# Reordering the layer-B input cuts on the Vector engine, explicit cut indices for its waits, and extra filler matmuls on the Tensor engine at start-up

A Trainium2 kernel in raw Bass, reviewed for correctness before it was run.

## The reference

~~~python
import math
import jax, jax.numpy as jnp
from jax import lax
import numpy as np
D_MODEL = 1024
BATCH = 1
SEQ = 256
DEPTH = 2
N_HEADS = 16
HEAD_DIM = D_MODEL // N_HEADS
N_A_LAYERS = DEPTH // 2
N_B_LAYERS = DEPTH - N_A_LAYERS
Q_BLOCK = 128
DILATED_GROUPS = ((128, 1), (512, 4), (2048, 16))
N_GROUPS = len(DILATED_GROUPS)
NUM_BUCKETS = 32
MAX_DISTANCE = 2048
D_FF = -(-8 * D_MODEL // (3 * 256)) * 256
RMS_EPS = 1e-6
NEG_INF = -1e30
kernel_name = "yoco_stickbreak_dilated_hybrid"
def rms_norm(x, g):
    xf = x.astype(jnp.float32)
    y = xf * lax.rsqrt(jnp.mean(xf * xf, axis=-1, keepdims=True) + RMS_EPS)
    return (y * g.astype(jnp.float32)).astype(x.dtype)
def swiglu(x, w_gate_up, w_down):
    gate, up = jnp.split(x @ w_gate_up, 2, axis=-1)
    return (jax.nn.silu(gate) * up) @ w_down
def stick_breaking_attention(q, k, v):
    b, h, s, dh = q.shape
    nb = s // Q_BLOCK
    scale = dh ** -0.5
    kf = k.astype(jnp.float32)
    vf = v.astype(jnp.float32)
    qb = q.reshape(b, h, nb, Q_BLOCK, dh).transpose(2, 0, 1, 3, 4)
    key_pos = jnp.arange(s)
    def one_block(args):
        q_blk, j = args
        z = jnp.einsum('bhqd,bhkd->bhqk', q_blk.astype(jnp.float32), kf) * scale
        q_pos = j * Q_BLOCK + jnp.arange(Q_BLOCK)
        strict = key_pos[None, :] < q_pos[:, None]
        log_stay = jnp.where(strict, jax.nn.log_sigmoid(-z), 0.0)
        after = jnp.concatenate([log_stay[..., 1:], jnp.zeros_like(log_stay[..., :1])], axis=-1)
        log_a = jax.nn.log_sigmoid(z) + lax.cumsum(after, axis=3, reverse=True)
        a = jnp.where(strict, jnp.exp(log_a), 0.0)
        return jnp.einsum('bhqk,bhkd->bhqd', a, vf)
    out = lax.map(one_block, (qb, jnp.arange(nb)))
    return out.transpose(1, 2, 0, 3, 4).reshape(b, h, s, dh).astype(q.dtype)
def mixer_a(xn, w_qkv, w_o):
    b, s, _ = xn.shape
    qkv = (xn @ w_qkv).reshape(b, s, 3, N_HEADS, HEAD_DIM)
    q = qkv[:, :, 0].transpose(0, 2, 1, 3)
    k = qkv[:, :, 1].transpose(0, 2, 1, 3)
    v = qkv[:, :, 2].transpose(0, 2, 1, 3)
    o = stick_breaking_attention(q, k, v)
    return o.transpose(0, 2, 1, 3).reshape(b, s, D_MODEL) @ w_o
def to_strided_blocks(t, dilation):
    b, s, h, dh = t.shape
    L = s // dilation
    nb = -(-L // Q_BLOCK)
    t = t.reshape(b, L, dilation, h, dh).transpose(0, 2, 3, 1, 4)
    t = jnp.pad(t, ((0, 0), (0, 0), (0, 0), (0, nb * Q_BLOCK - L), (0, 0)))
    return t.reshape(b, dilation, h, nb, Q_BLOCK, dh)
def banded_keys(kb):
    prev = jnp.concatenate([jnp.zeros_like(kb[:, :, :, :1]), kb[:, :, :, :-1]], axis=3)
    return jnp.concatenate([prev, kb], axis=4)
def from_strided_blocks(t, s):
    b, d, h, nb, blk = t.shape[:5]
    rest = t.shape[5:]
    L = s // d
    t = t.reshape((b, d, h, nb * blk) + rest)[:, :, :, :L]
    t = jnp.moveaxis(t, 3, 1)
    return t.reshape((b, s, h) + rest)
def relative_bucket(distance):
    max_exact = NUM_BUCKETS // 2
    n = jnp.maximum(distance, 0)
    large = max_exact + (jnp.log(jnp.maximum(n, 1).astype(jnp.float32) / max_exact)
                         / math.log(MAX_DISTANCE / max_exact)
                         * (NUM_BUCKETS - max_exact)).astype(jnp.int32)
    large = jnp.minimum(large, NUM_BUCKETS - 1)
    return jnp.where(n < max_exact, n, large)
def dilated_group_attention(qb, kk, vv, rel_bias, window, dilation):
    nb = qb.shape[3]
    w_sub = window // dilation
    scale = HEAD_DIM ** -0.5
    i = jnp.arange(Q_BLOCK)[:, None]
    m = jnp.arange(2 * Q_BLOCK)[None, :]
    rel = Q_BLOCK + i - m
    band = (rel >= 0) & (rel <= w_sub)
    blk = jnp.arange(nb)[:, None, None]
    valid = band[None] & (blk * Q_BLOCK - Q_BLOCK + m[None] >= 0)
    bias = rel_bias[relative_bucket(rel * dilation)]
    bias = jnp.transpose(bias, (2, 0, 1))[:, None].astype(jnp.float32)
    s = jnp.einsum('brhnqd,brhnkd->brhnqk', qb.astype(jnp.float32), kk.astype(jnp.float32)) * scale + bias
    s = jnp.where(valid, s, NEG_INF)
    lse = jax.nn.logsumexp(s, axis=-1)
    p = jnp.exp(s - lse[..., None])
    o = jnp.einsum('brhnqk,brhnkd->brhnqd', p, vv.astype(jnp.float32))
    return o, lse
def shared_kv_from(x, g_kv, w_kv):
    b, s, _ = x.shape
    kv = (rms_norm(x, g_kv) @ w_kv).reshape(b, s, N_GROUPS, 2, N_HEADS, HEAD_DIM)
    out = []
    for g, (_, dilation) in enumerate(DILATED_GROUPS):
        out.append(banded_keys(to_strided_blocks(kv[:, :, g, 0], dilation)))
        out.append(banded_keys(to_strided_blocks(kv[:, :, g, 1], dilation)))
    return out
def mixer_b(xn, shared_kv, w_q, w_o, rel_bias):
    b, s, _ = xn.shape
    q = (xn @ w_q).reshape(b, s, N_GROUPS, N_HEADS, HEAD_DIM)
    outs, lses = [], []
    for g, (window, dilation) in enumerate(DILATED_GROUPS):
        qb = to_strided_blocks(q[:, :, g], dilation)
        o, lse = dilated_group_attention(qb, shared_kv[2 * g], shared_kv[2 * g + 1], rel_bias, window, dilation)
        outs.append(from_strided_blocks(o, s))
        lses.append(from_strided_blocks(lse, s))
    o = jnp.stack(outs, axis=0)
    lse = jnp.stack(lses, axis=0)
    wts = jax.nn.softmax(lse, axis=0)
    o = jnp.sum(wts[..., None] * o, axis=0)
    return o.reshape(b, s, D_MODEL).astype(xn.dtype) @ w_o
def setup_inputs(seed: int = 0) -> dict:
    key = jax.random.key(seed)
    ks = jax.random.split(key, 12)
    f32 = jnp.float32
    d = D_MODEL
    x = jax.random.normal(ks[0], (BATCH, SEQ, d), f32)
    norm_gains = 1.0 + 0.1 * jax.random.normal(ks[1], (DEPTH, 4, d), f32)
    w_qkv_a = jax.random.normal(ks[2], (N_A_LAYERS, d, 3 * d), f32) * d ** -0.5
    w_o_a = jax.random.normal(ks[3], (N_A_LAYERS, d, d), f32) * d ** -0.5
    g_kv = 1.0 + 0.1 * jax.random.normal(ks[4], (d,), f32)
    w_kv_b = jax.random.normal(ks[5], (d, N_GROUPS * 2 * d), f32) * d ** -0.5
    w_q_b = jax.random.normal(ks[6], (N_B_LAYERS, d, N_GROUPS * d), f32) * d ** -0.5
    w_o_b = jax.random.normal(ks[7], (N_B_LAYERS, d, d), f32) * d ** -0.5
    rel_bias = 0.5 * jax.random.normal(ks[8], (NUM_BUCKETS, N_HEADS), f32)
    w_gate_up = jax.random.normal(ks[9], (DEPTH, d, 2 * D_FF), f32) * d ** -0.5
    w_down = jax.random.normal(ks[10], (DEPTH, D_FF, d), f32) * D_FF ** -0.5
    return {"x": x, "norm_gains": norm_gains, "w_qkv_a": w_qkv_a, "w_o_a": w_o_a,
            "g_kv": g_kv, "w_kv_b": w_kv_b, "w_q_b": w_q_b, "w_o_b": w_o_b,
            "rel_bias": rel_bias, "w_gate_up": w_gate_up, "w_down": w_down}
def reference(x, norm_gains, w_qkv_a, w_o_a, g_kv, w_kv_b, w_q_b, w_o_b, rel_bias, w_gate_up, w_down):
    shared_kv = None
    for layer in range(DEPTH):
        g = norm_gains[layer]
        h = rms_norm(x, g[0])
        if layer < N_A_LAYERS:
            h = mixer_a(h, w_qkv_a[layer], w_o_a[layer])
        else:
            if layer == N_A_LAYERS:
                shared_kv = shared_kv_from(x, g_kv, w_kv_b)
            j = layer - N_A_LAYERS
            h = mixer_b(h, shared_kv, w_q_b[j], w_o_b[j], rel_bias)
        x = x + rms_norm(h, g[1])
        h = swiglu(rms_norm(x, g[2]), w_gate_up[layer], w_down[layer])
        x = x + rms_norm(h, g[3])
    return x
_drawn_inputs = setup_inputs
def setup_inputs(seed=0):
    import zlib
    import numpy as np
    out = dict(_drawn_inputs(seed))
    spreads = {}
    factors = {}
    for name, (base, spread) in spreads.items():
        noise = np.random.default_rng([zlib.crc32(name.encode()), seed]).standard_normal(out[name].shape)
        drawn = base * np.exp(spread * noise) if base else spread * noise
        out[name] = __import__('jax').numpy.asarray(drawn.astype(out[name].dtype))
    for name, factor in factors.items():
        out[name] = (out[name] * factor).astype(out[name].dtype)
    return out
~~~

## The kernel before

This version passed the check below.

Parts that the change does not touch are left out, as marked.

~~~python
import math
import numpy as np
import concourse.bass as bass
from concourse import mybir
from contextlib import ExitStack
D = 1024
SEQ = 256
P = 128
NT = SEQ // P
KT = D // P
NH = 16
DH = D // NH
PAIRS = NH // 2
FF = 2816
FC = 256
STEPS = FF // FC
GROUPS = ((128, 1), (512, 4), (2048, 16))
NG = len(GROUPS)
BUCKETS = 32
MAX_DISTANCE = 2048
EPS = 1e-6
SCALE = DH ** -0.5
OUTSIDE = -1e30
LOWEST = -3e38
HALF = D // 2
UNIT = 2048
RAW = 3
CUT = 6
WORK = 6784
# ... lines 30 to 35 left out
UNITS = FB0 + 3 * STEPS
# ... lines 37 to 54 left out
def build(nc, x, norm_gains, w_qkv_a, w_o_a, g_kv, w_kv_b, w_q_b, w_o_b, rel_bias, w_gate_up, w_down,
          square, mask, select, out):
    F32, F32R, BF16 = mybir.dt.float32, mybir.dt.float32r, mybir.dt.bfloat16
    ACT, ALU = mybir.ActivationFunctionType, mybir.AluOpType
# ... lines 59 to 68 left out
    bias_rows = nc.dram_tensor("bias_rows", [NH, 3 * P], F32, kind="Internal").ap()
    with ExitStack() as ctx:
        def sb(name, shape, dt=F32):
            return ctx.enter_context(nc.sbuf_tensor(name, shape, dt))
        def sem(name):
            return ctx.enter_context(nc.semaphore(name))
        bands = nc.dram_tensor("bands", [NH, P, 2 * P], F32, kind="Internal").ap()
        ROWS_TO_BANDS = bass.AP(bias_rows.tensor, bias_rows.offset + (P - 1), [[3 * P, NH], [-1, P], [1, 2 * P]])
# ... lines 77 to 79 left out
        xt = sb("xt", [P, 2, KT, SEQ], F32R)
        xkv = sb("xkv", [P, 2, KT, SEQ], F32R)
        ot = sb("ot", [P, 2, KT, SEQ], F32R)
        xn = sb("xn", [P, NT, D])
# ... lines 84 to 87 left out
        rows = sb("rows", [P, SEQ])
        ob = sb("ob", [P, NT, P])
        stat = sb("stat", [P, 48])
        expo = sb("expo", [P, 1])
        work = sb("work", [P, WORK])
        end = [0]
        def carve(n, at=None):
            end[0] = (end[0] if at is None else at) + n
            assert end[0] <= WORK
            return work[:, end[0] - n:end[0]]
# ... lines 98 to 102 left out
        WA = 3 * P
# ... lines 104 to 110 left out
        ell, spl, arg, wts = (carve(2 * WA).rearrange("p (h n) -> p h n", h=2) for _ in range(4))
        in_xkv = [xkv[:, n, :, :].rearrange("p k s -> p (k s)") for n in range(2)]
        spl_cut = [v[:, 0:2 * WA].rearrange("p (h n) -> p h n", h=2) for v in in_xkv]
        later_r, ones_r = (v[:, 2 * WA:2 * WA + P] for v in in_xkv)
# ... lines 115 to 132 left out
        ps = ctx.enter_context(nc.psum_tensor("ps", [P, 8 * 512], F32))
# ... lines 134 to 150 left out
        x_made, delta_made, xsq_made, hsq_made, xrs_made, hrs_made, mean_made = (sem(n) for n in (
            "x_made", "delta_made", "xsq_made", "hsq_made", "xrs_made", "hrs_made", "mean_made"))
        xt_done, xt_hi, xt_made, diag_made, rows_done, rows_made = (sem(n) for n in (
            "xt_done", "xt_hi", "xt_made", "diag_made", "rows_done", "rows_made"))
        acc_done = sem("acc_done")
        ot_hi, ot_made = sem("ot_hi"), sem("ot_made")
# ... lines 157 to 168 left out
        def size(s):
            return KT * P if s < WOA0 else 4 * NG * P if B0 <= s < WOB0 else UNIT
        def parts(s):
            if B0 <= s < WOB0:
                return NG
            first = FA0 if s < B0 else FB0
            n = s - first
            is_down = n >= 2 and (n - 2) % 3 == 2 or n == 3 * STEPS - 1
            return 1 if n < 0 or is_down else 2
        def arrived(s):
            return 16 * sum(parts(u) for u in range(s % RAW, s + 1, RAW))
        def hidden_at(i):
            return slice(2, 4) if i == STEPS - 1 else slice(0, 2)
        @block.sync
        def _(sp):
            def load(s, j, shape, src):
                dst = raw[:, s % RAW, 0:size(s)]
                if s >= RAW:
                    sp.wait_ge(lo_made, j * 6 + (s - RAW + 1))
                d, n = shape(dst), parts(s)
                for c in range(n):
                    sp.dma_start(d[:, :, c, :] if n > 1 else d, src[:, :, c, :] if n > 1 else src
                                 ).then_inc(landed[s % RAW], 16)
            def pair_a(p, j):
# ... lines 193 to 195 left out
            def pair_b(p, j):
                for n, c in enumerate((2, 0, 1) if p == 0 else (0, 1, 2)):
                    for half in range(2):
                        k4, cols = slice(4 * half, 4 * half + 4), ds(j * P + p * P, P)
                        load(B0 + 6 * p + 2 * n + half, j,
                             lambda r: r.rearrange("p (k g n) -> p k g n", k=4, g=NG),
                             q_dram[:, k4, :, cols] if c == 0 else kv_dram[:, c - 1, k4, :, cols])
            def gate_up(l, s, i, j):
                for half in range(2):
# ... lines 205 to 245 left out
        def _(pool):
            means = [0]
            def root(dst, src, made, more=0.0):
                pool.tensor_scalar(dst, src, more, EPS, ALU.add, ALU.add).then_inc(mean_made, 1)
                means[0] += 1
                pool.wait_ge(mean_made, means[0])
                pool.tensor_tensor(dst, dst, expo[:, :], ALU.pow).then_inc(made, 1)
            def stats(b):
                def output(t):
# ... lines 255 to 260 left out
                for n, part in enumerate(order):
                    part(n % 2 if b in (1, 3) else n // 2)
            def load_post(row):
                pool.dma_start(post, row.broadcast_to([P, D])).then_inc(post_in, 16)
# ... lines 265 to 305 left out
        def _(act):
# ... lines 307 to 312 left out
            def square_h(b, t, last, xs=1):
                for half in range(2):
                    if t == 0:
                        act.wait_ge(acc_done, 2 * b + 1)
                        if b >= 1:
                            act.wait_ge(xsq_made, NT * b + NT)
                    else:
                        act.wait_ge(*((acc_done, 2 * b + 2) if half == 0 else (w_used, last + 1)))
                        act.wait_ge(*((xsq_made, NT * (b + 1) + 1) if xs else (hsq_made, 2 * NT * b + 1 + half)))
                    cols = slice(HALF * half, HALF * half + HALF)
                    act.activation(squares[:, cols], ps[:, D * t + HALF * half:D * t + HALF * half + HALF], ACT.Square,
                                   scale=D ** -0.5, accum_out=h_sq[half](b, t)).then_inc(hsq_made, 1)
            def square_x(b, t):
                act.wait_ge(hsq_made, 2 * (NT * b + (1 if b == 1 else t)) + 2)
                if b == 1 and t == 1:
                    act.wait_ge(xsq_made, NT * (b + 1) + 1)
                act.wait_ge(x_made, 2 * (NT * b + t) + 2)
                act.activation(squares, xn[:, t, :], ACT.Square, scale=D ** -0.5, accum_out=x_sq(b + 1, t)
                               ).then_inc(xsq_made, 1)
            def cut_x(n, t, first_bank, dst, gain, after=None):
                for k in range(KT):
                    if k % 4 == 0 and after is not None:
                        act.wait_ge(xt_made, after + k + 4)
                    if k % 4 == 0:
                        act.wait_ge(xt_done, 4 * n + 2 * t + k // 4 + 1)
                    act.activation(dst[:, 0, k, P * t:P * t + P], bank(first_bank + k // 4, P * (k % 4), P), ACT.Copy,
                                   scale=gains[:, KT * gain + k:KT * gain + k + 1]).then_inc(xt_hi, 1)
            def boundary(b, last, gain):
                act.preload_act_table(ACT.Silu)
                square_h(b, 0, last)
                hi(last + 3)
                cut_x(b + 1, 0, 6, xt, gain)
                square_x(b, 0)
                square_h(b, 1, last)
                hi(last + 4)
                cut_x(b + 1, 1, 0, xt, gain)
                square_x(b, 1)
            def attend_a(a, j, between):
# ... lines 351 to 382 left out
            def value_b(p, j, t):
                par = p % 2
                if t == 0:
                    act.wait_ge(job_done, j * 6 + 3 * p + 3 if p else 1)
                    if p >= 1:
                        act.wait_ge(pvb_done, j * 4 + 2 * p)
                else:
                    act.wait_ge(w_used, j * 12 + B0 + 6 * p + 6 if p else B0 + 2)
                if p == 0:
                    act.wait_ge(xrs_made, NT * 2 + t + 1)
                act.activation(vb[:, t, :], bank((par + 1 + t) % 2 if p else t, 0, NG * P), ACT.Copy,
                               scale=x_rs(2, t)).then_inc(vb_made, 1)
            def step_b(p, j):
                s = B0 + 6 * p
                jj = j * 2
                hi(s + 4, jj)
# ... lines 399 to 409 left out
            def silu_of(l, s, i, j, t):
                if t == 0:
                    act.wait_ge(up0_done, j * 2 + l * STEPS + i + 1)
                else:
                    act.wait_ge(w_used, j * 6 + s + 2)
                if i >= 1:
# ... lines 416 to 438 left out
            act.wait_ge(gain_made, 1)
            cut_x(0, 0, 6, xt, 0)
            hi(A0)
            cut_x(0, 1, 4, xt, 0)
            hi(A0 + 1)
            for t in range(NT):
# ... lines 445 to 452 left out
                    act.wait_ge(later_in, 16)
                    act.wait_ge(ones_in, 16)
                    act.activation(later_r, later, ACT.Copy)
                    act.activation(ones_r, ones[:, :], ACT.Copy).then_inc(exact_made, 1)
            def step_a(a, j):
                s = A0 + 3 * a + 6
                attend_a(a, j, [lambda: (hi(s, j), hi(s + 1, j)), lambda: hi(s + 2, j)])
            step_a(0, 0)
            act.preload_act_table_set("natural_log_exp_and_others")
            with act.Fori(0, 2) as j:
                step_a(1, j)
                step_a(2, j)
            step_a(PAIRS - 3, 0)
            hi(WOA0)
            attend_a(PAIRS - 2, 0, [lambda: (hi(WOA0 + 1), hi(WOA0 + 2)), lambda: None])
            attend_a(PAIRS - 1, 0, [lambda: hi(WOA0 + 3), lambda: (hi(FA0), hi(FA0 + 1))])
            boundary(0, WOA0 + 3, 2)
            swiglu(0, FA0, [B0 - 1, B0, B0 + 1])
            hi(B0 + 2)
            hi(B0 + 3)
            for t in range(NT):
                square_h(1, t, B0 - 1, 0)
            cut_x(2, 0, 6, xkv, 8)
            square_x(1, 0)
            cut_x(2, 0, 6, xt, 4, 4 * KT)
            cut_x(2, 1, 4, xkv, 8)
            value_b(0, 0, 0)
            cut_x(2, 1, 4, xt, 4, 6 * KT)
            square_x(1, 1)
            value_b(0, 0, 1)
            act.preload_act_table(ACT.Exp)
            hi(B0 + 4)
            hi(B0 + 5)
            for u in range(6, 10):
                hi(B0 + u)
            with act.Fori(0, 3) as j:
                step_b(1, j)
                step_b(2, j)
            step_b(PAIRS - 1, 0)
            attend_b(PAIRS - 1, 0, 0)
            hi(FB0)
            transposed_b(PAIRS - 1, 0, 0)
            attend_b(PAIRS - 1, 0, 1)
            transposed_b(PAIRS - 1, 0, 1)
            hi(FB0 + 1)
            boundary(2, WOB0 + 3, 6)
            swiglu(1, FB0, [UNITS - 1])
            silu_of(1, UNITS - 4, STEPS - 1, 0, 1)
            for t in range(NT):
                square_h(3, t, UNITS - 1, 0)
        @block.vector
        def _(dve):
            def lo(s, j=0):
                dve.wait_ge(hi_made, j * 6 + s + 1)
                n, c = size(s), s % CUT
                dve.tensor_tensor(w_lo[:, c, 0:n], raw[:, s % RAW, 0:n], w_hi[:, c, 0:n].bitcast(F32), ALU.subtract
                                  ).then_inc(lo_made, 1)
            cuts = [0]
            def cut_x(t, first_bank, dst, gain, ks=range(KT)):
                for k in ks:
                    if k % 4 == 0:
                        cuts[0] += 4
                        dve.wait_ge(xt_hi, cuts[0])
                    dve.scalar_tensor_tensor(dst[:, 1, k, P * t:P * t + P], bank(first_bank + k // 4, P * (k % 4), P),
                                             gains[:, KT * gain + k:KT * gain + k + 1],
                                             dst[:, 0, k, P * t:P * t + P].bitcast(F32), ALU.mult, ALU.subtract
                                             ).then_inc(xt_made, 1)
            def update(b, t, halves=range(2)):
                for half in halves:
                    cols = slice(HALF * half, HALF * half + HALF)
                    n = 2 * (NT * b + t) + half + 1
                    if t:
                        dve.wait_ge(x_made, n - 2)
                    if half == 0:
                        dve.wait_ge(post_in, 16 * (b + 1))
                        dve.wait_ge(hrs_made, NT * b + t + 1)
                    dve.scalar_tensor_tensor(delta[:, cols], bank(2 * t + half), h_rs(b, t), post[:, cols],
                                             ALU.mult, ALU.mult).then_inc(delta_made, 1)
                    dve.wait_ge(delta_made, n)
                    dve.tensor_tensor(xn[:, t, cols], xn[:, t, cols], delta[:, cols], ALU.add).then_inc(x_made, 1)
            def boundary(b, s, gain):
                update(b, 0)
                cut_x(0, 6, xt, gain)
                lo(s)
                update(b, 1)
                cut_x(1, 0, xt, gain)
                lo(s + 1)
            def make_diagonal(n):
                dve.wait_ge(xrs_made, NT * n + NT)
                for t in range(NT):
                    inst = dve.tensor_scalar(ob[:, t, :], eye[:, :], x_rs(n, t), None, ALU.mult)
                inst.then_inc(diag_made, 1)
            def take_rows(use):
                dve.wait_ge(rows_done, use)
                dve.tensor_copy(rows[:, :], bank(2, 0, SEQ)).then_inc(rows_made, 1)
                dve.wait_ge(rows_made, use)
            def cut_ot(k, src, n):
                dve.tensor_copy(ot[:, 0, k, :], src).then_inc(ot_hi, 1)
                dve.wait_ge(ot_hi, n)
                dve.tensor_tensor(ot[:, 1, k, :], src, ot[:, 0, k, :].bitcast(F32), ALU.subtract).then_inc(ot_made, 1)
            def outputs_a(a, j):
                dve.wait_ge(pva_done, j * 2 + a + 1)
                cut_ot_at(j * 2 + a, bank(7, 0, SEQ), j * 2 + a + 1)
            def cut_ot_at(k, src, n):
                if isinstance(k, int):
                    cut_ot(k, src, n)
                    return
                src3 = src.rearrange("p (o n) -> p o n", o=1)
                dve.tensor_copy(ot[:, 0, ds(k, 1), :], src3).then_inc(ot_hi, 1)
                dve.wait_ge(ot_hi, n)
                dve.tensor_tensor(ot[:, 1, ds(k, 1), :], src3, ot[:, 0, ds(k, 1), :].bitcast(F32), ALU.subtract
                                  ).then_inc(ot_made, 1)
            def diagonals(buf):
# ... lines 566 to 609 left out
            def take_q01(p, j):
                par = p % 2
                dve.wait_ge(job_done, j * 6 + 3 * p + 1 if p else 2)
                dve.scalar_tensor_tensor(qb[:, par, 0:2, :], two(par), SCALE, rows2, ALU.mult, ALU.mult
                                         ).then_inc(qkb_made, 1)
            def take_q2k0(p, j):
                par = p % 2
                dve.wait_ge(job_done, j * 6 + 3 * p + 2 if p else 3)
                dve.scalar_tensor_tensor(qb[:, par, 2, :], bank(1 - par, 0, SEQ), SCALE, rows[:, :],
                                         ALU.mult, ALU.mult)
                dve.tensor_tensor(kb[:, par, 0, :], bank(1 - par, SEQ, SEQ), rows[:, :], ALU.mult
                                  ).then_inc(qkb_made, 1)
            def take_k12(p, j):
                par = p % 2
                dve.wait_ge(w_used, j * 12 + B0 + 6 * p + 4 if p else B0 + 6)
                dve.tensor_tensor(kb[:, par, 1:3, :], two(par), rows2, ALU.mult).then_inc(qkb_made, 1)
            def peaks(a, j, hh):
# ... lines 627 to 645 left out
            def take_o(a, j, hh):
# ... lines 647 to 651 left out
                for t in range(NT):
                    inst = dve.tensor_scalar(ob[:, t, DH * hh:DH * hh + DH], bank(5, DH * t, DH), inv[:, t:t + 1],
                                             None, ALU.mult)
                inst.then_inc(ob_made, 1)
# ... lines 656 to 658 left out
            def step_b(p, j):
                s, jj = B0 + 6 * p, j * 2
                peaks(p - 1, j, 0)
                lo(s + 4, jj)
# ... lines 663 to 686 left out
                dve.wait_ge(ht_done, j * 2 + n + 1)
                dve.tensor_copy(ot[:, 0, k, :], src).then_inc(ht_hi, 1)
                dve.wait_ge(ht_hi, j * 2 + n + 1)
                dve.tensor_tensor(ot[:, 1, k, :], src, ot[:, 0, k, :].bitcast(F32), ALU.subtract
                                  ).then_inc(ht_made, 1)
            def swiglu_step(l, i, j, units):
                lo(units[0], j)
                cut_hidden(l, i - 1, j)
                gated(l, i, j, 0)
                if len(units) > 1:
                    lo(units[1], j)
                gated(l, i, j, 1)
                if len(units) > 2:
                    lo(units[2], j)
            def swiglu(l, s0, last_units):
                gated(l, 0, 0, 0)
                lo(s0 + 4)
                gated(l, 0, 0, 1)
                swiglu_step(l, 1, 0, range(s0 + 5, s0 + 8))
                with dve.Fori(0, (STEPS - 3) // 2) as j:
                    for i in (2, 3):
                        swiglu_step(l, i, j, range(s0 + 3 * i + 2, s0 + 3 * i + 5))
                swiglu_step(l, STEPS - 1, 0, last_units)
            dve.memset(ob[:, :, :], 0.0).then_inc(zeros_made, 1)
            dve.wait_ge(gain_done, 1)
            dve.tensor_copy(gains[:, :], bank(3, 0, 9 * KT)).then_inc(gain_made, 1)
            dve.wait_ge(gain_made, 1)
            cut_x(0, 6, xt, 0)
            lo(A0)
            cut_x(1, 4, xt, 0)
            lo(A0 + 1)
            lo(A0 + 2)
            make_diagonal(0)
            lo(A0 + 3)
            take_rows(1)
            take_qk_a(0, 0)
            dve.wait_ge(bias_done, 1)
            dve.tensor_copy(bias_out[0:NH, :], ps[0:NH, 3 * 512:3 * 512 + 3 * P]).then_inc(bias_out_made, 1)
            lo(A0 + 4)
            take_v_a(0, 0)
            lo(A0 + 5)
            dve.wait_ge(mask_in_s, 16)
            dve.tensor_copy(mask_b[:, :, :], mask_in).then_inc(mask_made, 1)
            dve.wait_ge(strict_in, 16)
            step_a(1, 0)
            step_a(2, 0)
            with dve.Fori(0, 2) as j:
                step_a(3, j)
                step_a(4, j)
            outputs_a(PAIRS - 3, 0)
            lo(WOA0)
            scores_a(PAIRS - 2, 0)
            take_qk_a(PAIRS - 1, 0)
            take_v_a(PAIRS - 1, 0)
            stay_a(PAIRS - 2, 0)
            lo(WOA0 + 1)
            mask_a(PAIRS - 2, 0)
            scores_a(PAIRS - 1, 0)
            outputs_a(PAIRS - 2, 0)
            lo(WOA0 + 2)
            stay_a(PAIRS - 1, 0)
            lo(WOA0 + 3)
            mask_a(PAIRS - 1, 0)
            outputs_a(PAIRS - 1, 0)
            lo(FA0)
            lo(FA0 + 1)
            boundary(0, FA0 + 2, 2)
            swiglu(0, FA0, [B0 - 1, B0])
            cut_hidden(0, STEPS - 1, 0)
            lo(B0 + 1)
            lo(B0 + 2)
            update(1, 0)
            cut_x(0, 6, xkv, 8, range(4))
            update(1, 1, [0])
            cut_x(0, 6, xkv, 8, range(4, 8))
            update(1, 1, [1])
            cut_x(0, 6, xt, 4)
            lo(B0 + 3)
            cut_x(1, 4, xkv, 8)
            cut_x(1, 4, xt, 4)
            make_diagonal(2)
            lo(B0 + 4)
            lo(B0 + 5)
            take_rows(2)
            take_q01(0, 0)
            lo(B0 + 6)
            take_q2k0(0, 0)
            lo(B0 + 7)
            lo(B0 + 8)
            take_k12(0, 0)
            lo(B0 + 9)
            step_b(1, 0)
            step_b(2, 0)
            with dve.Fori(0, 2) as j:
                step_b(3, j)
                step_b(4, j)
            step_b(PAIRS - 1, 0)
            peaks(PAIRS - 1, 0, 0)
            lo(FB0)
            invert(PAIRS - 1, 0, 0)
            take_o(PAIRS - 1, 0, 0)
            peaks(PAIRS - 1, 0, 1)
            invert(PAIRS - 1, 0, 1)
            take_o(PAIRS - 1, 0, 1)
            outputs_b(PAIRS - 1, 0)
            lo(FB0 + 1)
            boundary(2, FB0 + 2, 6)
# ... lines 794 to 798 left out
        def _(pe):
            mm = nc.tensor.matmul
            def by_x(out, xs, ws, start, stop):
                mm(out, xs[0], ws[0], start=start, stop=False)
                mm(out, xs[0], ws[1], start=False, stop=False)
                return mm(out, xs[1], ws[0], start=False, stop=stop)
            def by_w(out, ws, xs, start, stop):
                mm(out, ws[0], xs[0], start=start, stop=False)
                mm(out, ws[0], xs[1], start=False, stop=False)
                return mm(out, ws[1], xs[0], start=False, stop=stop)
            def cut_unit(s, **dims):
                n = size(s)
                spec = "p (k g n) -> p k g n" if "g" in dims else "p (k n) -> p k n"
                return [w[:, s % CUT, 0:n].rearrange(spec, **dims) for w in (w_hi, w_lo)]
            def transpose_x(n, t, first_bank, halves=range(2)):
                for half in halves:
                    if n:
                        pe.wait_ge(x_made, 2 * (NT * (n - 1) + t) + half + 1)
                    for k in range(4 * half, 4 * half + 4):
                        inst = pe.transpose(bank(first_bank + half, P * (k % 4), P), xn[:, t, P * k:P * k + P],
                                            eye[:, :])
                    inst.then_inc(xt_done, 1)
            def spread_rows(use):
                pe.wait_ge(diag_made, use)
                for t in range(NT):
                    inst = mm(bank(2, P * t, P), ones[:, :], ob[:, t, :], start=True, stop=True)
                inst.then_inc(rows_done, 1)
            def project_a(p, j, c, b, col, ks=range(KT)):
                s = A0 + 3 * p + c
                pe.wait_ge(lo_made, j * 6 + s + 1)
                w = cut_unit(s, k=KT)
                for k in ks:
                    if p == 0 and c == 0:
                        pe.wait_ge(xt_made, KT + k + 1)
                    inst = by_w(bank(b, col, SEQ), [v[:, k, :] for v in w], [xt[:, n, k, :] for n in range(2)],
                                k == 0, k == KT - 1)
                if k == KT - 1:
                    inst.then_inc(w_used, 1)
            def scores_a(a, j):
# ... lines 838 to 840 left out
                for hh in range(2):
                    rows_ = slice(DH * hh, DH * hh + DH)
                    mm(bank(3 + hh, 0, SEQ), ka[rows_, 0:P], qa[rows_, :], start=True, stop=True)
                    inst = mm(bank(3 + hh, SEQ, P), ka[rows_, P:SEQ], qa[rows_, P:SEQ], start=True, stop=True)
                inst.then_inc(z_done, 1)
            def turn_v(a, j):
# ... lines 847 to 852 left out
            def sums_a(a, j):
# ... lines 854 to 856 left out
                for out_, w, cols in ((two_heads(5, SEQ), later_r, slice(0, SEQ)),
                                      (two_heads(5, SEQ)[:, :, P:SEQ], ones_r, slice(SEQ, WA)),
                                      (two_heads(6, P), later_r, slice(SEQ, WA))):
                    for n in range(2):
                        inst = mm(out_, w, spl_cut[n][:, :, cols], start=w is later_r and n == 0,
                                  stop=n == 1 and cols.stop == WA, skip_group_check=True)
                inst.then_inc(r_done, 1)
            def outputs_a(a, j):
# ... lines 865 to 868 left out
                for hh in range(2):
                    out = ps[DH * hh:DH * hh + DH, 7 * 512:7 * 512 + SEQ]
                    mm(out, va[:, DH * hh:DH * hh + DH], wts[:, hh, 0:SEQ], start=True, stop=False,
                       skip_group_check=True)
                    inst = mm(out[:, P:SEQ], va[:, P + DH * hh:P + DH * hh + DH], wts[:, hh, SEQ:WA],
                              start=False, stop=True, skip_group_check=True)
                inst.then_inc(pva_done, 1)
            def step_a(p, j):
# ... lines 877 to 884 left out
                project_a(p, j, 2, 1, 0, range(2, KT))
            def out_proj(s0, n0, t, ks):
                for k in ks:
                    s = s0 + k // 2
                    pe.wait_ge(lo_made, s + 1)
# ... lines 890 to 896 left out
                    if t == 1 and k % 2:
                        inst.then_inc(w_used, 1)
            def up(l, s, i, j, t, ks=range(KT)):
                if i >= 1:
                    pe.wait_ge(hid_made, j * 4 + 2 * (l * STEPS + i - 1) + t + 1)
                for k in ks:
                    if k % 4 == 0:
                        pe.wait_ge(lo_made, j * 6 + s + k // 4 + 1)
                    w = cut_unit(s + k // 4, k=4)
                    if i == 0:
                        pe.wait_ge(xt_made, (2 + 6 * l) * KT + KT * t + k + 1)
                    inst = by_x(bank(4 + t), [xt[:, n, k, P * t:P * t + P] for n in range(2)],
                                [v[:, k % 4, :] for v in w], k == 0, k == KT - 1)
                    if t == 1 and k % 4 == 3:
# ... lines 911 to 932 left out
            FH = [(f, half) for f in range(2) for half in range(2)]
# ... lines 934 to 961 left out
                up(l, s0, 0, 0, 1)
                swiglu_step(l, s0, 1, 0)
                with pe.Fori(0, (STEPS - 3) // 2) as j:
                    swiglu_step(l, s0, 2, j)
                    swiglu_step(l, s0, 3, j)
                last_steps(l, s0)
            def columns_b(p, jj, c, g, b, col):
                x_ = xt if c == 0 else xkv
                for k in range(KT):
                    s = B0 + 6 * p + 2 * (c if p else c + 1) + k // 4
                    if k % 4 == 0:
                        pe.wait_ge(lo_made, jj * 6 + s + 1)
                        w = cut_unit(s, k=4, g=NG)
                    if p == 0 and c == 0 and g == 0:
                        pe.wait_ge(xt_made, 7 * KT + k + 1)
                    inst = by_w(bank(b, col, SEQ), [v[:, k % 4, g, :] for v in w], [x_[:, n, k, :] for n in range(2)],
                                k == 0, k == KT - 1)
                    if g == NG - 1 and k % 4 == 3:
                        inst.then_inc(w_used, 1)
                return inst
            def values_b(p, jj, t, ks=range(KT)):
                for k in ks:
                    s = B0 + 6 * p + (4 if p else 0) + k // 4
                    if k % 4 == 0:
                        pe.wait_ge(lo_made, jj * 6 + s + 1)
                    w = cut_unit(s, k=4)
                    if p == 0:
                        pe.wait_ge(xt_made, (4 + 2 * t) * KT + k + 1)
                    inst = by_x(bank((p + 1 + t) % 2 if p else t, 0, NG * P), [xkv[:, n, k, P * t:P * t + P] for n in range(2)],
                                [v[:, k % 4, :] for v in w], k == 0, k == KT - 1)
                    if t == 1 and k % 4 == 3:
                        inst.then_inc(w_used, 1)
                if t == 0 and k == KT - 1:
                    inst.then_inc(job_done, 1)
            def scores_b(a, j, hh):
                par, r = a % 2, slice(DH * hh, DH * hh + DH)
                pe.wait_ge(qkb_made, j * 6 + 3 * a + 3)
                if 2 * a + hh >= 1:
                    pe.wait_ge(sum_made, j * 4 + 2 * a + hh)
                for g in range(NG):
                    mm(bank(2, P * g, P), qb[r, par, g, 0:P], kb[r, par, g, 0:P], start=True, stop=True)
                for g in range(NG):
                    inst = mm(ps[:, 3 * 512 + SEQ * g:3 * 512 + SEQ * g + SEQ], qb[r, par, g, P:SEQ],
                              kb[r, par, g, :], start=True, stop=True)
                inst.then_inc(s_done, 1)
            def transpose_b(a, j, hh):
                h = j * 4 + (2 * a + hh)
                pe.wait_ge(prob_made, h + 1)
                if 2 * a + hh >= 1:
                    pe.wait_ge(ob_made, h)
                if a >= 1 and hh == 0:
                    pe.wait_ge(ot_made, j * 2 + PAIRS + a)
                for n in range(3 * NG):
                    inst = pe.transpose(bank(5 + n // 3, P * (n % 3), P), prob[:, P * n:P * n + P], eye[:, :])
                inst.then_inc(pt_done, 1)
            def outputs_b(a, j, hh):
# ... lines 1018 to 1020 left out
                for t in range(NT):
                    blocks = [(g, kt) for g in range(NG) for kt in range(t + 1)]
                    for n, (g, kt) in enumerate(blocks):
                        at_ = W0 * t + P * n
                        inst = mm(bank(5, DH * t, DH), prob[:, at_:at_ + P],
                                  vb[:, kt, P * g + DH * hh:P * g + DH * hh + DH],
                                  start=n == 0, stop=n == len(blocks) - 1)
                inst.then_inc(pvb_done, 1)
            def turn_b(a, j):
                pe.wait_ge(ob_made, j * 4 + 2 * a + 2)
                for t in range(NT):
                    inst = pe.transpose(bank(6, P * t, P), ob[:, t, :], eye[:, :])
                inst.then_inc(obt_done, 1)
            def step_b(p, j):
                jj, par, a = j * 2, p % 2, p - 1
                scores_b(a, j, 0)
                pe.wait_ge(vb_made, j * 4 + 2 * p)
                columns_b(p, jj, 0, 0, par, 0)
                columns_b(p, jj, 0, 1, par, SEQ).then_inc(job_done, 1)
                transpose_b(a, j, 0)
                columns_b(p, jj, 0, 2, 1 - par, 0)
                columns_b(p, jj, 1, 0, 1 - par, SEQ).then_inc(job_done, 1)
                outputs_b(a, j, 0)
                scores_b(a, j, 1)
                pe.wait_ge(qkb_made, j * 6 + 3 * p + 1)
                columns_b(p, jj, 1, 1, par, 0)
                columns_b(p, jj, 1, 2, par, SEQ)
                transpose_b(a, j, 1)
                pe.wait_ge(qkb_made, j * 6 + 3 * p + 2)
                values_b(p, jj, 0)
                outputs_b(a, j, 1)
                pe.wait_ge(qkb_made, j * 6 + 3 * p + 3)
                values_b(p, jj, 1)
                turn_b(a, j)
            pe.wait_ge(zeros_made, 1)
            for _ in range(5):
                mm(bank(2, 0, SEQ), ob[:, 0, :], ob[:, :, :].rearrange("p t n -> p (t n)"), start=True, stop=True)
            pe.wait_ge(eye_in, 16)
            pe.wait_ge(gain_in_s, 16 * 2)
            pe.transpose(bank(3, 0, 9 * KT), gain_in[0:9 * KT, :], eye[0:9 * KT, 0:9 * KT]).then_inc(gain_done, 1)
            for t in range(NT):
                pe.wait_ge(x_in[t], 16)
                transpose_x(0, t, 6 - 2 * t)
            project_a(0, 0, 0, 0, 0)
            project_a(0, 0, 1, 0, SEQ)
            pe.wait_ge(ones_in, 16)
            spread_rows(1)
            pe.wait_ge(bias_in, 32)
            pe.wait_ge(gain_made, 1)
            mm(ps[0:NH, 3 * 512:3 * 512 + 3 * P], rel_in[0:BUCKETS, :], select_in[0:BUCKETS, :],
               start=True, stop=True).then_inc(bias_done, 1)
            project_a(0, 0, 2, 1, 0)
            pe.wait_ge(bias_out_made, 1)
            pe.wait_ge(exact_made, 1)
            step_a(1, 0)
            step_a(2, 0)
            with pe.Fori(0, 2) as j:
                step_a(3, j)
                step_a(4, j)
            last = PAIRS - 1
            scores_a(last - 1, 0)
            outputs_a(last - 2, 0)
            turn_v(last - 1, 0)
            project_a(last, 0, 0, 0, 0)
            project_a(last, 0, 1, 0, SEQ)
            project_a(last, 0, 2, 1, 0)
            sums_a(last - 1, 0)
            scores_a(last, 0)
            turn_v(last, 0)
            out_proj(WOA0, 0, 0, [0, 1])
            outputs_a(last - 1, 0)
# ... lines 1092 to 1145 left out
NAMES = ["x", "norm_gains", "w_qkv_a", "w_o_a", "g_kv", "w_kv_b", "w_q_b", "w_o_b", "rel_bias", "w_gate_up", "w_down"]
def kernel(**inputs):
# ... lines 1148 to 1151 left out
    for name, a in [(n, inputs[n]) for n in NAMES] + list(shape_constants().items()):
        a = np.ascontiguousarray(a)
        arrays[f"in_{name}"] = a
        args.append(nc.dram_tensor(f"in_{name}", a.shape, mybir.dt.from_np(a.dtype), kind="ExternalInput").ap())
    args.append(nc.dram_tensor("out_x", (1, SEQ, D), mybir.dt.float32, kind="ExternalOutput").ap())
# ... lines 1157 to 1159 left out
~~~

## The change

The change makes the second layer's value projection start sooner. The Vector engine now makes the low halves of both `xkv` tiles before those of `xt`, so `values_b(0, 0, 1)` no longer waits for an `xt` cut that it does not read. The running `cuts` counter becomes an explicit index `n`, because the Vector order now differs from the Scalar order. At start-up a `keep_busy` helper runs seven more matmuls on the zeroed `ob` between the input transposes and the first projection, so that the Tensor engine's clock stays up while weights and cuts arrive.

~~~diff
--- before.py
+++ after.py
@@ -476,9 +476,9 @@
             square_x(1, 0)
             cut_x(2, 0, 6, xt, 4, 4 * KT)
             cut_x(2, 1, 4, xkv, 8)
             value_b(0, 0, 0)
-            cut_x(2, 1, 4, xt, 4, 6 * KT)
+            cut_x(2, 1, 4, xt, 4, 5 * KT)
             square_x(1, 1)
             value_b(0, 0, 1)
             act.preload_act_table(ACT.Exp)
             hi(B0 + 4)
@@ -506,14 +506,12 @@
                 dve.wait_ge(hi_made, j * 6 + s + 1)
                 n, c = size(s), s % CUT
                 dve.tensor_tensor(w_lo[:, c, 0:n], raw[:, s % RAW, 0:n], w_hi[:, c, 0:n].bitcast(F32), ALU.subtract
                                   ).then_inc(lo_made, 1)
-            cuts = [0]
-            def cut_x(t, first_bank, dst, gain, ks=range(KT)):
+            def cut_x(n, t, first_bank, dst, gain, ks=range(KT)):
                 for k in ks:
                     if k % 4 == 0:
-                        cuts[0] += 4
-                        dve.wait_ge(xt_hi, cuts[0])
+                        dve.wait_ge(xt_hi, KT * n + k + 4)
                     dve.scalar_tensor_tensor(dst[:, 1, k, P * t:P * t + P], bank(first_bank + k // 4, P * (k % 4), P),
                                              gains[:, KT * gain + k:KT * gain + k + 1],
                                              dst[:, 0, k, P * t:P * t + P].bitcast(F32), ALU.mult, ALU.subtract
                                              ).then_inc(xt_made, 1)
@@ -530,13 +528,14 @@
                                              ALU.mult, ALU.mult).then_inc(delta_made, 1)
                     dve.wait_ge(delta_made, n)
                     dve.tensor_tensor(xn[:, t, cols], xn[:, t, cols], delta[:, cols], ALU.add).then_inc(x_made, 1)
             def boundary(b, s, gain):
+                n = 2 if b == 0 else 8
                 update(b, 0)
-                cut_x(0, 6, xt, gain)
+                cut_x(n, 0, 6, xt, gain)
                 lo(s)
                 update(b, 1)
-                cut_x(1, 0, xt, gain)
+                cut_x(n + 1, 1, 0, xt, gain)
                 lo(s + 1)
             def make_diagonal(n):
                 dve.wait_ge(xrs_made, NT * n + NT)
                 for t in range(NT):
@@ -710,11 +709,11 @@
             dve.memset(ob[:, :, :], 0.0).then_inc(zeros_made, 1)
             dve.wait_ge(gain_done, 1)
             dve.tensor_copy(gains[:, :], bank(3, 0, 9 * KT)).then_inc(gain_made, 1)
             dve.wait_ge(gain_made, 1)
-            cut_x(0, 6, xt, 0)
+            cut_x(0, 0, 6, xt, 0)
             lo(A0)
-            cut_x(1, 4, xt, 0)
+            cut_x(1, 1, 4, xt, 0)
             lo(A0 + 1)
             lo(A0 + 2)
             make_diagonal(0)
             lo(A0 + 3)
@@ -752,19 +751,18 @@
             lo(FA0 + 1)
             boundary(0, FA0 + 2, 2)
             swiglu(0, FA0, [B0 - 1, B0])
             cut_hidden(0, STEPS - 1, 0)
-            lo(B0 + 1)
-            lo(B0 + 2)
+            for u in range(1, 4):
+                lo(B0 + u)
             update(1, 0)
-            cut_x(0, 6, xkv, 8, range(4))
+            cut_x(4, 0, 6, xkv, 8, range(4))
             update(1, 1, [0])
-            cut_x(0, 6, xkv, 8, range(4, 8))
+            cut_x(4, 0, 6, xkv, 8, range(4, 8))
             update(1, 1, [1])
-            cut_x(0, 6, xt, 4)
-            lo(B0 + 3)
-            cut_x(1, 4, xkv, 8)
-            cut_x(1, 4, xt, 4)
+            cut_x(6, 1, 4, xkv, 8)
+            cut_x(5, 0, 6, xt, 4)
+            cut_x(7, 1, 4, xt, 4)
             make_diagonal(2)
             lo(B0 + 4)
             lo(B0 + 5)
             take_rows(2)
@@ -985,9 +983,9 @@
                     if k % 4 == 0:
                         pe.wait_ge(lo_made, jj * 6 + s + 1)
                     w = cut_unit(s, k=4)
                     if p == 0:
-                        pe.wait_ge(xt_made, (4 + 2 * t) * KT + k + 1)
+                        pe.wait_ge(xt_made, (4 + t) * KT + k + 1)
                     inst = by_x(bank((p + 1 + t) % 2 if p else t, 0, NG * P), [xkv[:, n, k, P * t:P * t + P] for n in range(2)],
                                 [v[:, k % 4, :] for v in w], k == 0, k == KT - 1)
                     if t == 1 and k % 4 == 3:
                         inst.then_inc(w_used, 1)
@@ -1051,17 +1049,20 @@
                 outputs_b(a, j, 1)
                 pe.wait_ge(qkb_made, j * 6 + 3 * p + 3)
                 values_b(p, jj, 1)
                 turn_b(a, j)
+            def keep_busy(n):
+                for _ in range(n):
+                    mm(bank(2, 0, SEQ), ob[:, 0, :], ob[:, :, :].rearrange("p t n -> p (t n)"), start=True, stop=True)
             pe.wait_ge(zeros_made, 1)
-            for _ in range(5):
-                mm(bank(2, 0, SEQ), ob[:, 0, :], ob[:, :, :].rearrange("p t n -> p (t n)"), start=True, stop=True)
+            keep_busy(5)
             pe.wait_ge(eye_in, 16)
             pe.wait_ge(gain_in_s, 16 * 2)
             pe.transpose(bank(3, 0, 9 * KT), gain_in[0:9 * KT, :], eye[0:9 * KT, 0:9 * KT]).then_inc(gain_done, 1)
             for t in range(NT):
                 pe.wait_ge(x_in[t], 16)
                 transpose_x(0, t, 6 - 2 * t)
+            keep_busy(7)
             project_a(0, 0, 0, 0, 0)
             project_a(0, 0, 1, 0, SEQ)
             pe.wait_ge(ones_in, 16)
             spread_rows(1)
~~~

## The check

The check is the build for the chip, then a run in the instruction-level simulator with its race detector on. The run must end, and the outputs must be finite and agree with the reference within bounds. The ways it can end:

A. it passes
B. a data race: two accesses to the same memory (SBUF, PSUM or DRAM) that nothing orders, a PSUM bank conflict among them
C. a semaphore race: a wait that different increments can meet, or an increment or clear that is not ordered with a wait and can change what the wait sees
D. deadlock or hang: instructions wait on each other for ever, whether the build finds the cycle, the simulator stops, or the run times out
E. NaN or inf turns up in an output or on the way
F. wrong values: finite, but they differ from the reference by more than the check allows
G. a read of memory that was never written or still holds another tile's data, or an access out of bounds
H. the build refuses the kernel: no space, an operand or instruction that the hardware rules do not allow, or a check of the builder such as low-precision accumulation
I. the chip stops the program with an error

## The review, before the run

**Cut order and `xt_hi`.** ACT makes the high halves in this order: initial t0, t1 (indices 0, 1), `boundary(0)` (2, 3), xkv t0 (4), xt t0 (5), xkv t1 (6), xt t1 (7), `boundary(2)` (8, 9). DVE now waits with `KT * n + k + 4` and passes 0, 1, 2, 3, 4, 4, 6, 5, 7, 8, 9. Each index names the right ACT cut. Safe.

**`xt_made`.** The DVE order is xkv t0 (4), xkv t1 (5), xt t0 (6), xt t1 (7).
- `values_b` waits for `(4 + t) * KT + k + 1`, which is 33..40 for t0 and 41..48 for t1. Both are right.
- `columns_b` keeps `7 * KT + k + 1`. That is xt t1, and xt t0 is complete by then. Right.
- `up` for layer 1 keeps base `8 * KT`. Right.

**PSUM banks 4 to 7, ACT against DVE.**
- ACT's second read of banks 4 and 5 waits for `xt_made` 44 and 48, which are the DVE xkv t1 reads.
- DVE's xkv t1 read waits for `xt_hi` 52 and 56. Its xt t1 read waits for 60 and 64.
- DVE's late xt t0 read of banks 6 and 7 meets no visible writer. The visible pair-0 work stays in banks 0 to 2, and `scores_b` waits for `qkb_made` 3.

**Deadlock.** DVE waiting for `xt_hi` 52 and 56 needs ACT past xt t0 (`xt_made` 36 and 40, already made) and past the t1 transposes (`x_made` 7 and 8, already made). ACT's `value_b(0, 0, 0)` needs only index 4. No cycle.

**Moved `lo(B0 + 3)`.** ACT issues `hi(B0 + 3)` before `square_h(1, ...)`. The following `update(1, 0)` already depended on that square through `hrs_made`. The raw slot is released by `lo_made` as before. Safe.

**`keep_busy(7)`: the place that deserves the least trust.** Each of these matmuls writes bank 2 and reads all of `ob`:
`mm(bank(2, 0, SEQ), ob[:, 0, :], ob[:, :, :].rearrange(...), start=True, stop=True)`.

Bank 2 is fine. Its next writer is `spread_rows` on the same engine, and its reader waits for `rows_done`.

The reads of `ob` are the trouble. DVE rewrites it in `make_diagonal(0)`:
`dve.tensor_scalar(ob[:, t, :], eye[:, :], x_rs(n, t), None, ALU.mult)`.

The old five matmuls preceded the gain transpose. Its `then_inc(gain_done, 1)` and DVE's `dve.wait_ge(gain_done, 1)` ordered those reads before the rewrite. The seven new ones come after the last `xt_done` increment (value 4) and carry no increment themselves. PE's next increment is `w_used` at the end of `project_a(0, 0, 0, 0, 0)`.

DVE's path to `make_diagonal(0)` is as follows:
- `gain_done`, which precedes the new matmuls.
- `xt_hi` 4..16, through ACT from `xt_done` 1..4, which also precede them.
- `hi_made` for the first three units. These are first uses of the six slots, so nothing should require `w_used`.
- `xrs_made` 2, the Pool root of the statistics of x, which have no visible need of PE.

The matching wait in PE, `diag_made` in `spread_rows`, gives only the opposite direction. So nothing visible makes DVE wait for these reads.

Seven matmuls probably end before the cuts, two more `lo` calls and the statistics do, so the values would likely come out right. A detector that goes by semaphore order still sees a write after an unordered read. The kernel already orders such reuse explicitly elsewhere, for example with the `x_made, n - 2` wait before `delta` is rewritten. A hidden wait in the omitted ACT or Pool lines could close the gap, but nothing shown suggests one.

**Shapes, dtypes, initialisation.** The filler repeats an expression that already passed, on an `ob` zeroed under `zeros_made`. Numerics do not change.

Chances: A 20%, B 72%, C 2%, D 2%, E 0.5%, F 2%, G 0.5%, H 0.5%, I 0.5%.

Forecast: B

## The result

The version failed with a data race.

~~~text
RaceCondition: Single-core race (core 0)
WRITE(ob) without proper synchronization with prior op READ(ob) which is PE instruction #29, but this WRITE is only synchronized with PE instructions through #22.
Prior Instruction I-2579 :  PE Matmult out=[dt.float32@ps_set+1024:[[4096, 128], [1, 256]]] in=[dt.float32@ob_set:[[256, 128], [1, 256]], dt.float32@ob_set:[[256, 128], [1, 128]]] start_tensor_calc=True stop_tensor_calc=True tile_size=(128, 128) tile_position=(0, 0) 
Current Instruction I-1497 : DVE TensorScalarPtr wait:S[xrs_made]>=2 out=[dt.float32@ob_set:[[256, 128], [1, 128]]] in=[dt.float32@eye_set:[[128, 128], [1, 128]], dt.float32@stat_set+8:[[48, 128], [1, 1]]] op0=AluOpType.mult reverse0=False op1=AluOpType.bypass reverse1=False apply_transpose=False is_tensor_scalar_addr=False is_scalar_tensor_tensor=False is_tensor_tensor_scan=False negate_second_output=False 
~~~

## The repair

A later version passed the same check. Against the failing version:

~~~diff
--- before.py
+++ after.py
@@ -700,19 +700,19 @@
             def swiglu(l, s0, last_units):
                 gated(l, 0, 0, 0)
                 lo(s0 + 4)
                 gated(l, 0, 0, 1)
                 swiglu_step(l, 1, 0, range(s0 + 5, s0 + 8))
                 with dve.Fori(0, (STEPS - 3) // 2) as j:
                     for i in (2, 3):
                         swiglu_step(l, i, j, range(s0 + 3 * i + 2, s0 + 3 * i + 5))
                 swiglu_step(l, STEPS - 1, 0, last_units)
-            dve.memset(ob[:, :, :], 0.0).then_inc(zeros_made, 1)
+            dve.memset(rows[:, :], 0.0).then_inc(zeros_made, 1)
             dve.wait_ge(gain_done, 1)
             dve.tensor_copy(gains[:, :], bank(3, 0, 9 * KT)).then_inc(gain_made, 1)
             dve.wait_ge(gain_made, 1)
             cut_x(0, 0, 6, xt, 0)
             lo(A0)
             cut_x(1, 1, 4, xt, 0)
             lo(A0 + 1)
             lo(A0 + 2)
             make_diagonal(0)
@@ -1046,19 +1046,19 @@
                 transpose_b(a, j, 1)
                 pe.wait_ge(qkb_made, j * 6 + 3 * p + 2)
                 values_b(p, jj, 0)
                 outputs_b(a, j, 1)
                 pe.wait_ge(qkb_made, j * 6 + 3 * p + 3)
                 values_b(p, jj, 1)
                 turn_b(a, j)
             def keep_busy(n):
                 for _ in range(n):
-                    mm(bank(2, 0, SEQ), ob[:, 0, :], ob[:, :, :].rearrange("p t n -> p (t n)"), start=True, stop=True)
+                    mm(bank(2, 0, SEQ), rows[:, 0:P], rows[:, :], start=True, stop=True)
             pe.wait_ge(zeros_made, 1)
             keep_busy(5)
             pe.wait_ge(eye_in, 16)
             pe.wait_ge(gain_in_s, 16 * 2)
             pe.transpose(bank(3, 0, 9 * KT), gain_in[0:9 * KT, :], eye[0:9 * KT, 0:9 * KT]).then_inc(gain_done, 1)
             for t in range(NT):
                 pe.wait_ge(x_in[t], 16)
                 transpose_x(0, t, 6 - 2 * t)
             keep_busy(7)
~~~

## Which parts matter

Each of these was run through the same check:

- only the part of the repair at lines 709 to 709 (from `dve.memset(ob[:, :, :], 0.0).then_inc(zeros_made, 1)`) of the failing version: read memory that it had not written, or went out of bounds ("RuntimeError: Attempt to read data for sbuf tensor ob (id: 18) accessed memory that's uninitialized")
- only the part of the repair at lines 1055 to 1055 (from `mm(bank(2, 0, SEQ), ob[:, 0, :], ob[:, :, :].rearrange("p t n -> p (t `) of the failing version: read memory that it had not written, or went out of bounds ("RuntimeError: Attempt to read data for sbuf tensor rows (id: 17) accessed memory that's uninitialized")

## Why

The fault lies in the call `keep_busy(7)` placed after the input transposes, together with the buffer the helper reads. Each filler is `mm(bank(2, 0, SEQ), ob[:, 0, :], ob[:, :, :].rearrange(...), ...)`, so it reads the whole of `ob`. DVE rewrites `ob` in `make_diagonal(0)`, and no semaphore places that write after the seven new reads.

The numbers in the message can be counted out. PE issues five fillers (1 to 5), the gain transpose (6), and eight transposes for each of the two tiles (7 to 22). The seven new fillers are 23 to 29. Instruction 22 is the last transpose and carries the fourth `xt_done` increment.

DVE learns of 22 in this way. ACT's second `cut_x`, at k = 4, waits for `xt_done` 4 and then raises `xt_hi` to 16. DVE's `cut_x(1, 1, 4, xt, 0)` waits at k = 4 for `8 * 1 + 4 + 4 = 16`.

The fillers carry no `then_inc`, and PE's next increment is `w_used` at the end of the first `project_a`. When DVE reaches `make_diagonal(0)`, having waited for `xrs_made` 2, its knowledge of PE therefore still stops at 22. The message says the same: the read is "PE instruction #29", and the write is "only synchronized with PE instructions through #22". The write starts at offset 0 of `ob` and is 128 columns wide, so it is the t = 0 multiply.

The earlier version ran the same expression safely because its only fillers were 1 to 5. They precede the gain transpose, whose `gain_done` increment DVE awaits before anything else that touches `ob`. Moving the expression into a helper did no harm; calling it a second time, later in the PE stream, did.

The repair moves the fillers' operands and the zeroing memset from `ob` to `rows`. The first visible rewrite of `rows` is `take_rows(1)`, which begins with `dve.wait_ge(rows_done, use)`. That increment is on the last matmul of `spread_rows(1)`, which stands after `keep_busy(7)` in PE's program. The rewrite thus waits for an instruction behind every filler, so the repair cures the race through an existing edge and does not merely hide it.

Both lines are needed. With only the memset moved, the fillers read an `ob` that was never written. With only the matmul moved, they read a `rows` that was never written. Both part runs failed in exactly that way. The memset of `ob` served only the fillers, since `make_diagonal(0)` writes all of `ob` before `spread_rows` reads it.

The explicit cut index, the new cut order, the changed `5 * KT` and `(4 + t) * KT` waits and the moved `lo(B0 + 3)` have nothing to do with the fault. The repair leaves them as they are and the repaired version passes. An increment on the last filler with a DVE wait before `make_diagonal(0)` should also order the two, at the cost of holding DVE; this was not run.

## On a chip

By the code, no wrong value should follow even if the two overlap: the fillers' result is never read, because `spread_rows` overwrites the same 256 columns of bank 2 with `start=True`, and DVE's diagonals do not depend on the fillers. The Trainium skill's page "Trainium Architecture — The Big Picture" calls unsynchronised concurrent access to the same memory a real hazard, but nothing shown says that a late SBUF read damages the write. On this evidence the checker objects to an ordering whose outcome is discarded.

## The review in hindsight

The forecast was right, and the deciding step was to ask which PE increment DVE had seen on its way to `make_diagonal(0)`. The review listed those waits one by one and noted that the seven fillers come after `xt_done` 4 "and carry no increment themselves". The message confirms that with its 22 against 29. The review also saw that the old five fillers had been covered by `gain_done`, so that the same expression was safe in one place and not in the other.

One step rests on a weaker reason than it needs. The review says the values would likely come out right because seven matmuls "probably end before the cuts, two more `lo` calls and the statistics do". The firmer reason needs no timing: bank 2 is overwritten by `spread_rows` before `take_rows` reads it, so the fillers' values never matter.

## What to carry to other kernels

When a block of instructions is repeated later in an engine's stream, check its reads as well as its outputs: each operand's next writer must be ordered after the new copy's last instruction that reads it, for example by a wait for an increment on that instruction or on one that completes after it. An ordering that held for the first copy, here through `gain_done`, says nothing of the second. Filler work whose result is discarded is still checked for races, so check that the next writer of its operands waits for an instruction that completes no earlier than the last filler. Check the initialisation together with the operands, since here either move alone read memory that was never written.
